# A change to a kernel

A Trainium2 kernel in raw Bass. Each change is traced through the code before it is run; then its result is given, and at the end why.

## The inputs

From the reference program:

~~~python
D_MODEL = 1024
BATCH = 1
SEQ = 256
DEPTH = 2
N_A_LAYERS = DEPTH // 2
N_B_LAYERS = DEPTH - N_A_LAYERS
D_FF = 4 * D_MODEL
NORM_EPS = 1e-6
RWKV_HEAD = 64
RWKV_HEADS = D_MODEL // RWKV_HEAD
D_DECAY_LORA = 64
D_AAA_LORA = 64
D_GATE_LORA = 160
GN_EPS = 64e-5
NSA_HEADS = 16
NSA_GROUPS = 4
NSA_HPG = NSA_HEADS // NSA_GROUPS
HEAD_DIM = 64
CMP_LEN = 32
CMP_STRIDE = 16
CMP_RATIO = CMP_LEN // CMP_STRIDE
SLC_LEN = 64
SLC_RATIO = SLC_LEN // CMP_STRIDE
TOP_N = 16
WINDOW = 512
PHI_HIDDEN = 128
Q_BLOCK = 64
N_KV_SLOTS = 6
FORCED_SCORE = 1e4
NEG_INF = -1e30
kernel_name = 'hybrid_rwkv7_nsa_yoco'
~~~

The reference program's inputs, by name, type and shape:

~~~text
x: float32 [1, 256, 1024]
c: float32 [1, 1024]
ada_w: float32 [2, 1024, 6144]
ada_b: float32 [2, 6144]
norm_g: float32 [2, 4, 1024]
mlp_up: float32 [2, 1024, 4096]
mlp_down: float32 [2, 4096, 1024]
rw_mu: float32 [1, 6, 1024]
rw_r: float32 [1, 1024, 1024]
rw_k: float32 [1, 1024, 1024]
rw_v: float32 [1, 1024, 1024]
rw_o: float32 [1, 1024, 1024]
rw_w0: float32 [1, 1024]
rw_wa: float32 [1, 1024, 64]
rw_wb: float32 [1, 64, 1024]
rw_a0: float32 [1, 1024]
rw_aa: float32 [1, 1024, 64]
rw_ab: float32 [1, 64, 1024]
rw_ga: float32 [1, 1024, 160]
rw_gb: float32 [1, 160, 1024]
rw_kk: float32 [1, 1024]
rw_ka: float32 [1, 1024]
rw_rk: float32 [1, 16, 64]
rw_lng: float32 [1, 1024]
rw_lnb: float32 [1, 1024]
kv_norm_g: float32 [1024]
kv_ada_w: float32 [1024, 2048]
kv_ada_b: float32 [2048]
kv_w: float32 [1024, 1536]
cmp_pos_k: float32 [32, 64]
cmp_pos_v: float32 [32, 64]
cmp_k_w1: float32 [2048, 128]
cmp_k_w2: float32 [128, 64]
cmp_v_w1: float32 [2048, 128]
cmp_v_w2: float32 [128, 64]
nsa_wqg: float32 [1, 1024, 1072]
nsa_wo: float32 [1, 1024, 1024]
~~~

## The kernel

This version passes the check below. Parts that the changes do not touch are left out, as marked.

~~~python
import numpy as np
import concourse.bass as bass
from concourse import mybir
from contextlib import ExitStack
F32 = mybir.dt.float32
F32R = mybir.dt.float32r
BF16 = mybir.dt.bfloat16
ALU = mybir.AluOpType
ACT = mybir.ActivationFunctionType
AX = mybir.AxisListType
P = 128
D = 1024
S = 256
DFF = 4096
KC = D // P
TB = S // P
H = 16
N = 64
NCH = S // N
G = 4
NCMP = 15
RING = 4
# ... lines 23 to 28 left out
class Tally:
    def __init__(self, sem):
        self.sem, self.n = sem, 0
    def next(self, k=1):
        self.n += k
        return self.n
class Steps:
    def __init__(self, eng, sem):
        self.eng, self.own = eng, Tally(sem)
    def do(self, ins):
        ins.then_inc(self.own.sem, 1)
        self.eng.wait_ge(self.own.sem, self.own.next())
    def tell(self, ins, tally):
        ins.then_inc(tally.sem, 1)
        self.eng.wait_ge(tally.sem, tally.next())
def hybrid_kernel(nc, A, out):
    ctx = ExitStack()
    with ctx:
        base = 16512
        def at(name, shape, dt, kb):
            return nc.alloc_sbuf_tensor_at(name, shape, dt, offset=base + int(kb * KB))
        def sem(name):
            return ctx.enter_context(nc.semaphore(name))
        raw = [at(f"raw{i}", [P, 2048], F32, 8 * i) for i in range(RING)]
        whi = [at(f"whi{i}", [P, 4, 512], F32R, 32 + 8 * i) for i in range(RING)]
        wlo = [at(f"wlo{i}", [P, 4, 512], F32R, 8 * i) for i in range(RING)]
        R = 64
        hF = at("hF", [P, KC, S], F32, R)
        xxF = at("xxF", [P, KC, S], F32, R + 8)
        xm = [at("xm0", [P, KC, S], F32, R + 32), at("xm1", [P, KC, S], F32, R + 112.5)]
        prkF = at("prkF", [P, KC, S], F32, R + 16)
        xhi = [at("xhi0", [P, KC, S], F32R, R + 24), at("xhi1", [P, KC, S], F32R, R + 104.5)]
        xlo = [at("xlo0", [P, KC, S], F32R, R + 32), at("xlo1", [P, KC, S], F32R, R + 112.5)]
# ... lines 62 to 64 left out
        kF = at("kF", [P, KC, S], F32, R + 64)
# ... lines 66 to 69 left out
        krF = at("krF", [P, NCH, KC, 2, N], F32, R + 104.5)
        bk = at("bk", [P, NCH, KC, P], F32, R)
        kaF = at("kaF", [P, KC, S], F32, R + 88)
# ... lines 73 to 79 stand in the diff
        waa = at("waa", [P, KC, 2, 64], F32, R + 96.5)
        waam = at("waam", [P, KC, 2, 64], F32, R + 100.5)
        wab = at("wab", [P, D], F32, 184.5)
# ... lines 83 to 87 left out
        gb1 = at("gb1", [P, D], F32, 192.5)
        acc = at("acc", [P, D], F32, 184.5)
        gt = [at(f"gt{i}", [P, D], F32, 188.5 + 4 * i) for i in range(2)]
        indt = at("indt", [P, D], F32, 196.5)
        C0 = 200.5
        ident = at("ident", [P, P], F32, C0)
        ones = at("ones", [P, P], F32, C0 + .5)
        centre = at("centre", [P, P], F32, C0 + 1)
        ind = at("ind", [P, KC, H], F32, C0 + 1.5)
# ... lines 97 to 103 stand in the diff
        pairs = at("pairs", [P, P], F32, C0 + 3.25)
        parity = at("parity", [P, P], F32, C0 + 6.75)
        own16 = at("own16", [H, KC], F32, C0 + 7.25)
        vec = at("vec", [P, 192], F32, C0 + 6)
        ps = ctx.enter_context(nc.psum_tensor("ps", [P, 8, 512], F32))
# ... lines 109 to 115 stand in the diff
        V = {n: vec[:, 8 * i:8 * i + 8] for i, n in enumerate(names)}
        ss, std, rstd = (vec[:, 72 + 2 * i:74 + 2 * i] for i in range(3))
        epsc = vec[:, 78:79]
        ssa = vec[:, 184:186]
# ... lines 120 to 129 stand in the diff
        s_ws = sem("weight_parts_used")
        s_ada = sem("ada_piece_used")
        late_in = [sem(f"late_ada_loaded{i}") for i in range(LATE_RING)]
        s_late = sem("late_ada_piece_used")
        c_act, c_dve, c_pool = sem("act_step"), sem("dve_step"), sem("pool_step")
        s_pt_ps, s_pt, s_sig_c = sem("params_transposed"), sem("params_copied"), sem("sigmoid_c")
        s_xhat, s_xT, s_h = sem("xhat"), sem("xhat_transposed"), sem("h_ready")
# ... lines 137 to 142 stand in the diff
        s_xhi, s_xlo = sem("x_high_part"), sem("x_low_part")
        s_proj_ev = sem("projection_half_copied")
# ... lines 145 to 167 left out
        W_AT = [p for p, x in enumerate(stream) if x[0] == "W"]
        A_AT = [p for p, x in enumerate(stream) if x[0] == "A"]
# ... lines 170 to 279 left out
        n_cf, n_pr = sem("prob_factors"), [sem(f"probs_block{i}") for i in range(TB)]
# ... lines 281 to 292 left out
        def place_feed_forward(layer):
# ... lines 294 to 298 left out
            last = [x for pair_ in zip(down(6), down(7)) for x in pair_]
# ... lines 300 to 315 left out
        def loaded(eng, p):
            eng.wait_ge(raw_in[p % RING], 16 * (p // RING + 1))
# ... lines 318 to 328 stand in the diff
                if p >= RING:
# ... lines 330 to 335 stand in the diff
                sp.dma_start(raw[p % RING][:, :].rearrange("p (k n) -> p k n", **shape), src)\
                  .then_inc(raw_in[p % RING], 16)
                used.append((kind, a if kind == "A" else w))
                if kind == "W" and w in LATE_AFTER:
                    n = LATE_AFTER[w]
                    if n == 0:
                        sp.wait_ge(n_z, NCH)
                    if n == 28:
                        sp.wait_ge(n_zlo, NCH + 3)
                    if n >= LATE_RING:
                        sp.wait_ge(s_late, n - LATE_RING + 1)
# ... lines 347 to 371 stand in the diff
                                      pattern=pattern, channel_multiplier=by))
# ... lines 373 to 384 stand in the diff
            for e in range(2):
                rows = slice(64 * e, 64 * e + 64)
# ... lines 387 to 393 left out
            st.do(g.memset(tri[:, :, :], 1.0))
            for e in range(2):
# ... lines 396 to 416 stand in the diff
            zeroed = Tally(s_zeroed)
            pool.wait_ge(s_bk, NCH)
            st.do(g.memset(qb[1][:, :, :, :], 0.0))
            pool.wait_ge(s_ws, 10)
# ... lines 421 to 430 left out
            pool.wait_ge(s_ws, 11)
# ... lines 432 to 435 left out
            def level_blocks(c, h, level):
                js = slice(4 * h, 4 * h + 4)
# ... lines 438 to 445 left out
            def begin_step(c, h):
                js = slice(4 * h, 4 * h + 4)
# ... lines 448 to 453 left out
            def level_step(c, h, level):
                if level >= 3:
                    pool.wait_ge(s_z_ps[h], 5 * c + level - 2)
# ... lines 457 to 470 left out
            def norm_row(dst, layer, which):
                pool.dma_start(dst[:, :], A["norm_g"][layer, which:which + 1, :].to_broadcast([P, D])).then_inc(n_nrow, 16)
            pool.wait_ge(s_cols, 3)
            norm_row(nrow[0], 0, 1)
            pool.wait_ge(s_bkt, 2 * NCH)
            pool.dma_start(xr[:, :, :], A["x"][0].rearrange("(b p) n -> p b n", p=P)).then_inc(n_xr, 16)
# ... lines 477 to 479 left out
            for n, (_, bias, part) in enumerate(late_parts[0:7]):
                pool.dma_start(acc7[0:1, D * n:D * n + D], bias[D * part:D * part + D].unsqueeze(0)).then_inc(n_acc5, 16)
# ... lines 482 to 486 left out
            pool.dma_start(gt[1][0:1, :], A["ada_b"][1:2, 4 * D:5 * D]).then_inc(n_acc5, 16)
            mk = Tally(n_masks)
            pool.wait_ge(n_gate_ps, 3)
            pool.dma_start(wg[:, :, :], A["nsa_wqg"][0, :, D:D + 48].rearrange("(k p) n -> p k n", p=P)).then_inc(n_wg, 16)
            for i, (a, b) in enumerate((("cmp_k_w1", "cmp_k_w2"), ("cmp_v_w1", "cmp_v_w2"))):
                pool.dma_start(w1[i][:, :, :], A[a].rearrange("(p r) n -> r p n", r=P)).then_inc(n_w1, 16)
                for n in range(2 - i):
                    dst = w2[1][:, :] if i else w2[0][:, n, :]
                    pool.dma_start(dst, A[b][:, :]).then_inc(n_w1, 16)
# ... lines 496 to 527 left out
            st.do(g.memset(acc_g[:, :], 0.0))
            pool.dma_start(acc_g[0:1, :], A["ada_b"][1:2, 5 * D:6 * D]).then_inc(n_acc5, 16)
# ... lines 530 to 535 stand in the diff
            act.dma_start(rows2[0:64, :], A["norm_g"].rearrange("l n (k p) -> (l n k) p", p=P)).then_inc(s_rows, 16)
# ... lines 537 to 546 stand in the diff
                if q >= RING:
                    act.wait_ge(s_ws, q - RING + 1)
                ks = slice(0, 4) if part is None else slice(2 * part, 2 * part + 2)
# ... lines 550 to 571 stand in the diff
                sc.activation(xhi[i][:, js, :], xm[i][:, js, :], ACT.Copy).then_inc(s_xhi, 1)
            def projected(n, dst):
                act.wait_ge(s_ws, 2 * n + 2)
                sc.activation(dst, bank(2 * (n % 2), 2), ACT.Copy).then_inc(s_proj_ev, 1)
            def outer_sigmoid(n, dst, c0):
                act.wait_ge(s_l2, n)
                for j in range(KC):
                    ins = sc.activation(dst[:, j, :], ps[:, 4 + j // 2, (j % 2) * S:(j % 2) * S + S],
# ... lines 580 to 596 stand in the diff
            act.wait_ge(s_cum, 1)
            sc.activation(sgF[:, :, :], cumF[:, :, :], ACT.Exp, scale=-DECAY).then_inc(s_dec, 1)
            act.wait_ge(s_dec, 1)
            sc.activation(cumF[:, :, :], cumF[:, :, :], ACT.Exp, scale=DECAY).then_inc(s_dec, 1)
            outer_sigmoid(2, aF, A0)
            projected(1, half(kF, 1))
            act.wait_ge(s_t2, 2)
            for j in range(KC):
                ins = sc.activation(kaF[:, j, :], aF[:, j, :], ACT.Identity, scale=pt1[:, KAC + j:KAC + j + 1],
                                    bias=V["omka"][:, j:j + 1])
            ins.then_inc(s_kaf, 1)
            weight_high(6)
            act.wait_ge(s_kk, KK_SCALED)
            sc.activation(gF[:, :, :], kkF[:, :, :], ACT.Square).then_inc(s_kks, 1)
# ... lines 611 to 618 stand in the diff
            weight_high(8)
            projected(2, half(tmpF, 0))
            weight_high(9)
            act.wait_ge(s_l2, 3)
            for i in range(4):
                ins = sc.activation(gF[:, 2 * i:2 * i + 2, :].rearrange("p j t -> p (j t)"), bank(4 + i), ACT.Copy)
# ... lines 625 to 632 left out
            def copy_step(c, h):
# ... lines 634 to 638 left out
                sc.activation(knr[par][rows, :, h, :, :].rearrange("p j a t -> p j (a t)"),
                              krF[rows, c, :, :, :].rearrange("p j a t -> p j (a t)"), ACT.Copy).then_inc(s_krc, 1)
            def turn_step(c, h):
                js = slice(4 * h, 4 * h + 4)
# ... lines 643 to 646 left out
            def values_step(c, h):
# ... lines 648 to 652 left out
                sc.activation(uv[par][rows, :, h, :], v, ACT.Copy).then_inc(s_v, 1)
# ... lines 654 to 658 left out
            def z_step(c, h, level):
                js = slice(4 * h, 4 * h + 4)
                act.wait_ge(s_z_ps[h], 5 * c + level + 1)
                sc.activation(zs[:, js, :].rearrange("p j t -> p (j t)"), bank(2 * h)[:, 0:256], ACT.Copy)\
                  .then_inc(s_zs[h], 1)
            def w_step(c):
                act.wait_ge(s_w_ps, c + 1)
                sc.activation(wc[:, :, :].rearrange("p j t -> p (j t)"), bank(6), ACT.Copy).then_inc(s_w, 1)
# ... lines 667 to 681 left out
            def y_step(c):
                act.wait_ge(s_y_ps, c + 1)
                sc.activation(yF[:, :, N * c:N * c + N], bank(7).rearrange("p (j t) -> p j t", j=KC),
                              ACT.Copy).then_inc(s_y, 1)
# ... lines 686 to 692 left out
            def variance_step(c):
                act.wait_ge(n_var_ps, c + 1)
                sc.activation(rs16[0:H, :], ps[0:H, 7, 0:N], ACT.Sqrt, scale=1.0 / N, bias=gnepsc[0:H, :]).then_inc(n_gstd, 1)
# ... lines 696 to 797 left out
            act.wait_ge(s_ws, kv0 + 2)
            sc.activation(kcF[:, :, :, :].rearrange("p a m t -> p (a m t)"), bank(0, 2), ACT.Copy).then_inc(n_kc, 1)
            weight_high(kv0 + 3)
            for br in range(2):
                weight_high(kv0 + 4 + 2 * br)
                act.wait_ge(s_ws, kv0 + 4 + 2 * br)
# ... lines 804 to 814 left out
            sc.activation(gateF[:, :], ps[0:48, 6, 0:S], ACT.Sigmoid).then_inc(n_gF, 1)
            def q_half(n):
                act.wait_ge(s_ws, q0 + 2 * n + 2)
                sc.activation(qT[:, 4 * n:4 * n + 4, :].rearrange("p j t -> p (j t)"), bank(4 * n, 2), ACT.Copy,
                              scale=N ** -0.5).then_inc(n_qT, 1)
# ... lines 820 to 823 left out
            sc.activation(hx[:, :, :], hx[:, :, :], ACT.Tanh, scale=GELU).then_inc(n_tanh, 1)
            q_half(1)
            def exps(u):
# ... lines 827 to 831 left out
                for n in range(4):
                    src = ps[:, 2 * (u % 2) + n // 2, keys * (n % 2):keys * (n % 2) + keys]
# ... lines 834 to 836 left out
            def o_high(part):
                units, j0, j1 = ((8, 0, 4), (14, 4, 7), (16, 7, 8))[part]
                act.wait_ge(n_o, units)
                sc.activation(ohi[:, j0:j1, :], oT[:, j0:j1, :], ACT.Copy).then_inc(n_zhi, 1)
# ... lines 841 to 850 left out
            def cmp_turned():
                act.wait_ge(n_pcT_ps, 1)
                sc.activation(pcT[:, :, :, :].rearrange("p b h q -> p (b h q)"), bank(6), ACT.Copy).then_inc(n_pcT, 1)
# ... lines 854 to 862 left out
            for b in range(TB):
                post_norm(b, 4, len(W_AT))
        @block.vector
        def _(v):
            st = Steps(v, c_dve)
            dv = nc.vector
# ... lines 869 to 881 stand in the diff
                    src, c = raw[A_AT[a] % RING][:, D * k:D * k + D], V["cs"][:, 2 * i + k:2 * i + k + 1]
                    if fresh and i == 0 and k == 0:
                        ins = dv.tensor_scalar(dst[:, :], src, c, None, ALU.mult)
                    else:
                        ins = dv.scalar_tensor_tensor(dst[:, :], src, c, dst[:, :], ALU.mult, ALU.add)
# ... lines 887 to 901 stand in the diff
                    st.tell(dv.scalar_tensor_tensor(dst, src, 1.0, norm, ALU.add, ALU.mult), T["cols"])
            def weight_low(q, part=None):
                v.wait_ge(s_hi, q + 1)
                i = W_AT[q] % RING
                ks = slice(0, 4) if part is None else slice(2 * part, 2 * part + 2)
# ... lines 907 to 931 stand in the diff
                    ins = dv.scalar_tensor_tensor(dst[:, j, :], xxF[:, j, :], pt1[:, m:m + 1], hF[:, j, :],
                                                  ALU.mult, ALU.add)
                    st.tell(ins, T["mix"]) if j == js[-1] else st.do(ins)
            def x_low(i, h):
                v.wait_ge(s_xhi, T["xlo"].n + 1)
                js = slice(4 * h, 4 * h + 4)
                st.tell(dv.tensor_tensor(xlo[i][:, js, :], xm[i][:, js, :], xhi[i][:, js, :].bitcast(F32), ALU.subtract),
                        T["xlo"])
            low_js, high_js = range(4), range(4, KC)
            chunked = lambda t, c: t[:, :, N * c:N * c + N]
            def bk_part(c, x, swap):
                for e in range(2):
                    rows, first = slice(64 * e, 64 * e + 64), 1 - e if swap else e
                    ins = dv.tensor_tensor(bk[rows, c, :, 64 * first:64 * first + 64], chunked(x, c)[rows],
                                           chunked(cumF, c)[rows], ALU.mult)
                    st.tell(ins, T["bk"]) if (e and not swap) else st.do(ins)
            def kr(c):
# ... lines 949 to 975 stand in the diff
            weight_low(4)
            v.wait_ge(s_dec, 1)
            st.do(dv.tensor_copy(PL, sgF[:, :, :].rearrange("p j (c t) -> p c j t", t=N)[:, :, :, N - 1]))
            weight_low(5)
# ... lines 980 to 983 left out
            v.wait_ge(s_ws, 4)
# ... lines 985 to 1028 left out
            def prep_step(c, h):
                js = slice(4 * h, 4 * h + 4)
                par = c % 2
                v.wait_ge(s_prep_ps, 2 * c + h + 1)
                for e in range(2):
                    own = slice(64 * e, 64 * e + 64)
                    ins = dv.tensor_copy(xt_[par][own, js, :], prepared(c, h)[own, :, e, 0, :])
                    st.tell(ins, T["xt"]) if e else st.do(ins)
            def mask_step(c, h, level):
# ... lines 1038 to 1043 stand in the diff
                v.wait_ge(s_prep_ps, 2 * c + h + 1)
                e = level
                own, other = slice(64 * e, 64 * e + 64), slice(64 * (1 - e), 64 * (1 - e) + 64)
                st.do(dv.tensor_tensor(
                    knr[par][other, js, e, :, :].rearrange("p j a t -> p j (a t)"),
# ... lines 1049 to 1054 left out
            def p_step(c, h, level):
                par = c % 2
                v.wait_ge(s_p_ps[h], 5 * c + level + 1)
# ... lines 1058 to 1184 left out
                        ins = dv.scalar_tensor_tensor(dst, late[a % LATE_RING][:, D * k:D * k + D], V["cs"][:, n:n + 1],
                                                      dst, ALU.mult, ALU.add)
                        st.tell(ins, T["late"]) if k else st.do(ins)
                def low(q):
                    weight_low(q)
                    if q in LATE_AFTER:
                        ada_late(LATE_AFTER[q])
# ... lines 1192 to 1309 left out
            def o_low(part):
                n, j0, j1 = ((NCH + 1, 0, 4), (NCH + 2, 4, 7), (NCH + 3, 7, 8))[part]
# ... lines 1312 to 1334 left out
            for b in range(TB):
                post_norm(b, gB[1], 4)
        @block.tensor
# ... lines 1338 to 1375 stand in the diff
                    ins = mm(ps[:, 4, 0:S], waam[:, k, :, :].rearrange("p i n -> p (i n)"), xxF[:, k, :], start=False,
                             stop=(k == KC - 1))
# ... lines 1378 to 1384 stand in the diff
                        ins = mm(ps[0:m1 - m0, b, 0:S], ga[:, k, m0:m1], tmpF[:, k, :], start=(k == 0), stop=(k == KC - 1))
                ins.then_inc(s_l1, 1)
# ... lines 1387 to 1400 left out
            def parts_ready(q):
                pe.wait_ge(s_hi, q + 1)
                pe.wait_ge(s_lo, q + 1)
            def weights_by_x(q, m_out, hi, lo, k0, first, last):
                parts_ready(q)
                b = W_AT[q] % RING
                for m, out_ in enumerate(m_out):
                    for k in range(4):
                        cols = slice(P * m, P * m + P)
                        mm(out_, whi[b][:, k, cols], hi[:, k0 + k, :], start=(first and k == 0 and m % 2 == 0),
                           stop=False, skip_group_check=True)
                        mm(out_, whi[b][:, k, cols], lo[:, k0 + k, :], start=False, stop=False, skip_group_check=True)
                        ins = mm(out_, wlo[b][:, k, cols], hi[:, k0 + k, :], start=False, stop=(last and k == 3),
# ... lines 1414 to 1437 stand in the diff
            ins.then_inc(s_kk_ps, 1)
            projection(5)
# ... lines 1440 to 1453 left out
            def features(q, cols0, m_out, hi, lo, k0, first):
                b = W_AT[q] % RING
                for m, out_ in enumerate(m_out):
                    cols = slice(cols0 + P * m, cols0 + P * m + P)
                    for k in range(4):
# ... lines 1459 to 1461 left out
                        ins = mm(out_, wlo[b][:, k, cols], hi[:, k0 + k, :], start=False, stop=False,
                                 skip_group_check=True)
                return ins
            def token_block(q, t, cols, out_, hi, lo, k0, first, ks=range(4)):
                b, rows = W_AT[q] % RING, slice(P * t, P * t + P)
                for k in ks:
                    mm(out_, hi[:, k0 + k, rows], whi[b][:, k, cols], start=(first and k == 0), stop=False,
                       skip_group_check=True)
                    mm(out_, lo[:, k0 + k, rows], whi[b][:, k, cols], start=False, stop=False,
                       skip_group_check=True)
                    ins = mm(out_, hi[:, k0 + k, rows], wlo[b][:, k, cols], start=False, stop=False,
                             skip_group_check=True)
                return ins
            def tokens(q, cols, outs, hi, lo, k0, first):
                for t, out_ in enumerate(outs):
                    ins = token_block(q, t, cols, out_, hi, lo, k0, first(t))
# ... lines 1478 to 1480 left out
            def gate_row(src, b0):
                for n in range(2):
# ... lines 1483 to 1488 stand in the diff
                js = range(4 * h, 4 * h + 4)
                mine = [(j, e) for j in js for e in range(2)]
                if h == 0:
                    pe.wait_ge(s_bk, c + 1)
                    pe.wait_ge(s_kr, c + 1)
                    if c:
# ... lines 1495 to 1497 left out
                        if c == 3:
                            pe.wait_ge(s_cols, 3)
# ... lines 1500 to 1506 left out
            def turn_step(c, h):
                js = range(4 * h, 4 * h + 4)
# ... lines 1509 to 1526 left out
            def cols_step(c):
                pe.wait_ge(s_ada, 12 + 4 * c)
                pe.wait_ge(s_v, 2 * c + 6)
                ada_columns(gt[1] if c else acc, 4, 0)
            def start_step(c, h):
                js = range(4 * h, 4 * h + 4)
# ... lines 1533 to 1545 left out
            def z_step(c, h, level):
# ... lines 1547 to 1549 left out
                pe.wait_ge(s_xc[h], 5 * c + level + 1)
                if level:
                    pe.wait_ge(s_tt[h], 5 * c + level)
# ... lines 1553 to 1559 left out
            def p_step(c, h, level):
                par = c % 2
                js = range(4 * h, 4 * h + 4)
                pe.wait_ge(s_zs[h], 5 * c + level + 1)
# ... lines 1564 to 1914 left out
~~~

## The check

Each version is built for the chip and then run in the instruction-level simulator with its race detector on. The run must end, and the outputs must be finite and agree with the reference within bounds. A version can fail by a data race, a semaphore race, a deadlock, NaN or inf, wrong values, a read of memory that it has not written, or a refusal by the build. The simulator fills memory that was never written with NaN and refuses most reads of bytes that still belong to an earlier tile.

## Change 1, to the kernel above

~~~diff
--- before.py
+++ after.py
@@ -73,7 +73,9 @@
         xt = at("xt", [P, TB, D], F32, R + 80)
         junk = at("junk", [P, D], F32, R + 88)
         acc1 = at("acc1", [P, D], F32, R + 92)
-        rows1 = at("rows1", [120, P], F32, R + 40)
+        rows1 = at("rows1", [112, P], F32, R + 40)
+        crow = at("crow", [8, P], F32, R + 41.5)
+        csx = at("csx", [P, N], F32, R + 16)
         rows2 = at("rows2", [112, P], F32, R + 40.5)
         rows3 = at("rows3", [48, P], F32, R + 41)
         scanmask = at("scanmask", [P, KC * S], F32, R + 88)
@@ -97,7 +99,7 @@
         tri = at("tri", [P, 2, N], BF16, C0 + 2)
         lm = at("lm", [P, 6, N], BF16, C0 + 2.25)
         idc = at("idc", [P, N], F32, C0 + 3)
-        pt1 = at("pt1", [P, 120], F32, C0 + 3.75)
+        pt1 = at("pt1", [P, 112], F32, C0 + 3.75)
         pt2 = at("pt2", [P, 112], F32, C0 + 4.25)
         pt3 = at("pt3", [P, 48], F32, C0 + 4.75)
         s16 = at("s16", [P, S], F32, C0 + 5)
@@ -109,7 +111,7 @@
         def bank(b, n=1):
             return ps[:, b:b + n, :].rearrange("p b c -> p (b c)")
         MU = {n: 8 * i for i, n in enumerate("rwkvag")}
-        W0, A0, KKC, KAC, RKC, LNG, LNB, KVG, CC = range(48, 120, 8)
+        W0, A0, KKC, KAC, RKC, LNG, LNB, KVG = range(48, 112, 8)
         NG = 0
         KVB, POSK, POSV = 64, 80, 96
         names = ["gm", "sh", "omka", "cs", "neg", "gm2", "sh2", "gmkv", "shkv"]
@@ -120,10 +122,11 @@
         gnepsc = vec[:, 79:80]
         PL = vec[:, 80:112].rearrange("p (c j) -> p c j", j=KC)
         s_rows = sem("rows_loaded")
-        s_x = sem("x_loaded")
+        s_x, s_crow = sem("x_loaded"), sem("c_loaded")
         s_lora, s_lora_out = sem("lora_inner_weights_loaded"), sem("lora_outer_weights_loaded")
         s_gate_bias = sem("gate_bias_loaded")
         s_const = sem("constants_made")
+        IDENT_ONES, ZEROS, SCANMASK, HEAD_TABLES, ALL_MADE = 1, 2, 3, 4, 5
         raw_in = [sem(f"raw_loaded{i}") for i in range(RING)]
         s_hi = sem("weight_high_part")
         s_lo = sem("weight_low_part")
@@ -137,6 +140,7 @@
         s_ss = sem("rms_std")
         s_rstd = sem("rms_rstd")
         s_cols_ps, s_cols = sem("ada_columns_psum"), sem("ada_columns")
+        SLABS = 2
         s_hA, s_mix = sem("h_upper_half_ready"), sem("mix_ready")
         s_l1, s_t1 = sem("lora_inner_psum"), sem("lora_inner")
         s_l2, s_t2 = sem("lora_outer_psum"), sem("lora_outer")
@@ -318,11 +322,7 @@
         @block.sync
         def _(sp):
             col = lambda a: a.rearrange("(k p) -> k p", p=P)
-            for n, at_row in (("c", CC), ("rw_w0", W0), ("rw_a0", A0), ("rw_kk", KKC)):
-                sp.dma_start(rows1[at_row:at_row + 8, :], col(A[n][0])).then_inc(s_rows, 16)
-            sp.dma_start(rows1[KVG:KVG + 8, :], col(A["kv_norm_g"])).then_inc(s_rows, 16)
-            sp.dma_start(rows1[RKC:RKC + 8, :], A["rw_rk"][0].rearrange("(j e) n -> j (e n)", e=2)).then_inc(s_rows, 16)
-            sp.dma_start(rows3[:, :], col(A["ada_b"][0])).then_inc(s_rows, 16)
+            sp.dma_start(crow[:, :], col(A["c"][0])).then_inc(s_crow, 16)
             used = []
             w = a = 0
             for p, (kind, src) in enumerate(stream):
@@ -330,6 +330,8 @@
                     k, n = used[p - RING]
                     if k == "A":
                         sp.wait_ge(s_ada, n + 1)
+                        if n in (3, 7):
+                            sp.wait_ge(s_cols_ps, 1 if n == 3 else 3)
                     else:
                         sp.wait_ge(s_ws, n + 1)
                 shape = dict(k=2 if kind == "A" else 4)
@@ -347,25 +349,33 @@
                     sp.dma_start(late[n % LATE_RING][:, :].rearrange("p (k n) -> p k n", k=2), late_pieces[n][1])\
                       .then_inc(late_in[n % LATE_RING], 16)
                 a, w = a + (kind == "A"), w + (kind == "W")
+                if p == RING - 1:
+                    for n, at_row in (("rw_w0", W0), ("rw_a0", A0), ("rw_kk", KKC)):
+                        sp.dma_start(rows1[at_row:at_row + 8, :], col(A[n][0])).then_inc(s_rows, 16)
+                    sp.dma_start(rows1[KVG:KVG + 8, :], col(A["kv_norm_g"])).then_inc(s_rows, 16)
+                    sp.dma_start(rows1[RKC:RKC + 8, :], A["rw_rk"][0].rearrange("(j e) n -> j (e n)", e=2)).then_inc(s_rows, 16)
+                    sp.dma_start(rows3[:, :], col(A["ada_b"][0])).then_inc(s_rows, 16)
                 if p == 8:
                     for i, n in enumerate(("rw_wa", "rw_aa")):
                         sp.dma_start(waa[:, :, i, :], A[n][0].rearrange("(k p) n -> p k n", p=P)).then_inc(s_lora, 16)
                 if p == 9:
-                    sp.wait_ge(s_cols_ps, 1)
+                    sp.wait_ge(s_cols_ps, 2)
                     for i, n in enumerate(("rw_wb", "rw_ab")):
                         sp.dma_start(wab[64 * i:64 * i + 64, :], A[n][0]).then_inc(s_lora_out, 16)
                 if p == 10:
                     sp.dma_start(ga[:, :, :], A["rw_ga"][0].rearrange("(k p) n -> p k n", p=P)).then_inc(s_lora_out, 16)
-                    sp.wait_ge(s_const, 1)
+                    sp.wait_ge(s_const, ZEROS)
                     sp.dma_start(gb0[:, :], A["rw_gb"][0, 0:P, :]).then_inc(s_lora_out, 16)
                     sp.dma_start(gb1[0:32, :], A["rw_gb"][0, P:160, :]).then_inc(s_lora_out, 16)
             for b in range(TB):
                 sp.wait_ge(n_x, 7 + b)
                 sp.dma_start(out[0, P * b:P * b + P, :], xr[:, b, :]).then_inc(n_out, 16)
             sp.wait_ge(n_out, 16 * TB)
+        POOL_LOW = 3
         @block.gpsimd
         def _(pool):
             st = Steps(pool, c_pool)
+            wlow = Tally(s_lo)
             g = nc.gpsimd
             def select(view, base, pattern, by, op=ALU.is_ge, fill=0.0):
                 st.do(g.affine_select(out=view, in_=view, compare_op=op, fill=fill, base=base,
@@ -373,12 +383,12 @@
             st.do(g.memset(ident[:, :], 0.0))
             select(ident[:, :], 0, [[-1, P]], 1, ALU.not_equal, 1.0)
             st.do(g.memset(epsc, 1e-6))
+            cst = Tally(s_const)
+            st.tell(g.memset(ones[:, :], 1.0), cst)
             st.do(g.memset(gnepsc, 64e-5))
             st.do(g.memset(s16[:, :], 0.0))
             st.do(g.memset(tg1[:, :], 0.0))
-            st.do(g.memset(gb1[:, :], 0.0))
-            cst = Tally(s_const)
-            st.tell(g.memset(ones[:, :], 1.0), cst)
+            st.tell(g.memset(gb1[:, :], 0.0), cst)
             st.do(g.memset(ind[:, :, :], 0.0))
             st.do(g.memset(centre[:, :], 0.0))
             st.do(g.memset(pairs[:, :], 0.0))
@@ -396,21 +406,34 @@
                 for i in range(2):
                     select(tri[64 * e:64 * e + 64, i, :], i - 1, [[1, N]], -1)
             st.do(g.memset(lm[:, :, :], 0.0))
-            for level in range(6):
+            def level_mask(level):
                 b = 1 << level
                 for e in range(2):
                     v = lm[64 * e:64 * e + 64, level, :].rearrange("p (u a w) -> p u a w", a=2, w=b)[:, :, 1, :]
                     st.do(g.memset(v, -1.0))
                     select(v, 0, [[-2 * b, 32 // b], [0, b]], 1)
                     select(v, b - 1, [[2 * b, 32 // b], [0, b]], -1)
+            for level in range(4):
+                level_mask(level)
+            def weight_low(q):
+                pool.wait_ge(s_hi, q + 1)
+                i = W_AT[q] % RING
+                st.tell(g.tensor_tensor(wlo[i][:, :, :], raw[i][:, :].rearrange("p (k n) -> p k n", k=4),
+                                        whi[i][:, :, :].bitcast(F32), ALU.subtract), wlow)
+            for q in range(POOL_LOW):
+                weight_low(q)
+            pool.wait_ge(s_cols, 2)
+            st.do(g.memset(scanmask[:, :], 1.0))
+            st.tell(g.memset(scanmask[:, :].rearrange("p (u t) -> p u t", t=N)[:, :, 0:1], 0.0), cst)
+            g.memset(vec[:, 112:113], 0.0).then_inc(s_const, 1)
+            cst.next()
+            for level in range(4, 6):
+                level_mask(level)
             st.do(g.memset(idc[:, :], 0.0))
             for e in range(2):
                 select(idc[64 * e:64 * e + 64, :], 0, [[-1, N]], 1, ALU.not_equal, 1.0)
             cst.next()
-            g.memset(vec[:, 112:113], 0.0).then_inc(s_const, 1)
-            pool.wait_ge(s_cols, 2)
-            st.do(g.memset(scanmask[:, :], 1.0))
-            st.tell(g.memset(scanmask[:, :].rearrange("p (u t) -> p u t", t=N)[:, :, 0:1], 0.0), cst)
+            g.memset(vec[:, 113:114], 0.0).then_inc(s_const, 1)
             pool.wait_ge(s_l2, 3)
             st.do(g.memset(gt[0][:, :], 0.0))
             pool.dma_start(gt[0][0:1, :], A["ada_b"][0:1, 2 * D:3 * D]).then_inc(s_gate_bias, 16)
@@ -530,6 +553,13 @@
         @block.scalar
         def _(act):
             col = lambda a: a.rearrange("(k p) -> k p", p=P)
+            st = Steps(act, c_act)
+            sc = nc.scalar
+            act.dma_start(xt[:, :, :], A["x"][0].rearrange("(b p) n -> p b n", p=P)).then_inc(s_x, 16)
+            act.wait_ge(c_dve, 1)
+            st.do(sc.activation(std, std, ACT.Sigmoid))
+            act.wait_ge(s_pt_ps, 1)
+            sc.activation(V["neg"], ps[:, 6, 0:8], ACT.Sigmoid).then_inc(s_sig_c, 1)
             act.dma_start(rows1[0:48, :], A["rw_mu"][0].rearrange("i (k p) -> (i k) p", p=P)).then_inc(s_rows, 16)
             for n, at_row in (("rw_ka", KAC), ("rw_lng", LNG), ("rw_lnb", LNB)):
                 act.dma_start(rows1[at_row:at_row + 8, :], col(A[n][0])).then_inc(s_rows, 16)
@@ -537,10 +567,9 @@
             act.dma_start(rows2[KVB:KVB + 16, :], col(A["kv_ada_b"])).then_inc(s_rows, 16)
             act.dma_start(rows2[POSK:POSK + 16, :], A["cmp_pos_k"].rearrange("(a b) d -> a (b d)", b=2)).then_inc(s_rows, 16)
             act.dma_start(rows2[POSV:POSV + 16, :], A["cmp_pos_v"].rearrange("(a b) d -> a (b d)", b=2)).then_inc(s_rows, 16)
-            act.dma_start(xt[:, :, :], A["x"][0].rearrange("(b p) n -> p b n", p=P)).then_inc(s_x, 16)
-            act.wait_ge(s_const, 1)
-            st = Steps(act, c_act)
-            sc = nc.scalar
+            act.wait_ge(s_const, IDENT_ONES)
+            act.wait_ge(c_dve, 2)
+            sc.activation(csx[:, :], ones[:, 0:N], ACT.Copy, scale=V["cs"][:, 7:8]).then_inc(s_sig_c, 1)
             def weight_high(q, part=None):
                 i = W_AT[q] % RING
                 loaded(act, W_AT[q])
@@ -550,22 +579,27 @@
                 ins = sc.activation(whi[i][:, ks, :], raw[i][:, :].rearrange("p (k n) -> p k n", k=4)[:, ks, :], ACT.Copy)
                 if part != 0:
                     ins.then_inc(s_hi, 1)
-            act.wait_ge(s_pt, 1)
-            sc.activation(V["neg"], pt1[:, CC:CC + 8], ACT.Sigmoid).then_inc(s_sig_c, 1)
             act.wait_ge(s_x, 16)
             for b in range(TB):
                 st.do(sc.activation(junk[:, :], xt[:, b, :], ACT.Square, accum_out=ss[:, b:b + 1]))
             sc.activation(std, ss, ACT.Sqrt, scale=1.0 / D, bias=epsc).then_inc(s_ss, 1)
+            act.wait_ge(s_pt_ps, 2)
+            sc.activation(pt1[:, :], ps[:, 7, 0:112], ACT.Copy).then_inc(s_pt, 1)
+            sc.activation(pt2[:, :], ps[:, 7, 128:240], ACT.Copy)
+            sc.activation(pt3[:, :], ps[:, 7, 256:304], ACT.Copy).then_inc(s_pt, 1)
             act.wait_ge(s_rstd, 1)
             for b in range(TB):
                 sc.activation(xt[:, b, :], xt[:, b, :], ACT.Copy, scale=rstd[:, b:b + 1]).then_inc(s_xhat, 1)
             weight_high(0)
-            act.wait_ge(s_cols, 2)
-            act.wait_ge(s_xT, 1)
-            for j in range(4, KC):
-                ins = sc.activation(hF[:, j, :], ps[:, j // 2, (j % 2) * S:(j % 2) * S + S], ACT.Identity,
-                                    scale=V["gm"][:, j:j + 1], bias=V["sh"][:, j:j + 1])
-            ins.then_inc(s_hA, 1)
+            def h_chunk(j):
+                if j == 1:
+                    act.wait_ge(s_cols, 2)
+                    act.wait_ge(s_xT, 1)
+                sc.activation(hF[:, j, :], ps[:, 2 + j // 2, (j % 2) * S:(j % 2) * S + S], ACT.Identity,
+                              scale=V["gm"][:, j:j + 1], bias=V["sh"][:, j:j + 1]).then_inc(s_hA, 1)
+            def x_high_chunk(j):
+                act.wait_ge(s_mix, j + 1)
+                sc.activation(xhi[0][:, j, :], xm[0][:, j, :], ACT.Copy).then_inc(s_xhi, 1)
             def x_high(i, h, mixes):
                 act.wait_ge(s_mix, mixes)
                 js = slice(4 * h, 4 * h + 4)
@@ -580,17 +614,19 @@
                                         ACT.Sigmoid, bias=pt1[:, c0 + j:c0 + j + 1])
                 ins.then_inc(s_t2, 1)
             half = lambda t, h: t[:, 4 * h:4 * h + 4, :].rearrange("p j t -> p (j t)")
-            x_high(0, 0, 1)
+            h_chunk(1); h_chunk(2); x_high_chunk(0); h_chunk(3); x_high_chunk(1); h_chunk(4); h_chunk(5)
+            x_high_chunk(2); h_chunk(6); h_chunk(7); x_high_chunk(3)
             weight_high(1)
-            x_high(0, 1, 2)
+            for j in range(4, KC):
+                x_high_chunk(j)
             weight_high(2)
+            x_high(1, 0, 9)
+            x_high(1, 1, 10)
             act.wait_ge(s_l1, 1)
             sc.activation(twa[0:64, :], ps[0:64, 4, 0:S], ACT.Tanh)
             sc.activation(twa[64:128, :], ps[64:128, 4, 0:S], ACT.Copy).then_inc(s_t1, 1)
+            projected(0, half(kF, 0))
             weight_high(3)
-            x_high(1, 0, 3)
-            x_high(1, 1, 4)
-            projected(0, half(kF, 0))
             outer_sigmoid(1, sgF, W0)
             weight_high(4)
             weight_high(5)
@@ -611,8 +647,8 @@
             act.wait_ge(s_l1, 2)
             sc.activation(tg0[:, :], ps[:, 4, 0:S], ACT.Sigmoid)
             sc.activation(tg1[0:32, :], ps[0:32, 5, 0:S], ACT.Sigmoid).then_inc(s_t1, 1)
-            x_high(0, 0, 6)
-            x_high(0, 1, 7)
+            x_high(0, 0, 12)
+            x_high(0, 1, 13)
             weight_high(7)
             act.wait_ge(s_kk_ps, KK_SUMMED)
             sc.activation(s16[0:H, :], ps[0:H, 6, 0:S], ACT.Sqrt).then_inc(s_kks, 1)
@@ -869,13 +905,9 @@
             T = {n: Tally(s) for n, s in dict(pt=s_pt, rstd=s_rstd, h=s_h, cols=s_cols, mix=s_mix,
                  ada=s_ada, wlo=s_lo, cum=s_cum, kk=s_kk,
                  bk=s_bk, kr=s_kr, knr=s_knr, st=s_st).items()}
-            v.wait_ge(s_pt_ps, 1)
-            st.tell(dv.tensor_copy(pt1[:, :], ps[:, 7, 0:120]), T["pt"])
-            st.do(dv.tensor_copy(pt2[:, :], ps[:, 7, 128:240]))
-            st.tell(dv.tensor_copy(pt3[:, :], ps[:, 7, 256:304]), T["pt"])
+            st.do(dv.memset(std, 1.0))
             v.wait_ge(s_sig_c, 1)
-            st.do(dv.tensor_tensor(V["cs"], V["neg"], pt1[:, CC:CC + 8], ALU.mult))
-            st.do(dv.tensor_scalar(V["omka"], pt1[:, KAC:KAC + 8], -1.0, 1.0, ALU.mult, ALU.add))
+            st.do(dv.tensor_tensor(V["cs"], V["neg"], ps[:, 6, 0:8], ALU.mult))
             def ada_piece(a, dst, i, fresh, parts=range(2)):
                 loaded(v, A_AT[a])
                 for k in parts:
@@ -887,15 +919,17 @@
                     st.tell(ins, T["ada"]) if k else st.do(ins)
             def column(b, n):
                 return ps[:, b, 128 * n:128 * n + 8]
+            def spread_column(b):
+                return ps[:, b, :].rearrange("p (j n) -> p j n", n=N)[:, :, 0]
             def shift_cols(src, bias, dst):
-                v.wait_ge(s_cols_ps, T["cols"].n + 1)
+                v.wait_ge(s_cols_ps, (T["cols"].n + 1) * 2 if T["cols"].n < 2 else T["cols"].n + 1 + SLABS)
                 st.tell(dv.tensor_tensor(dst, src, bias, ALU.add), T["cols"])
             def scale_cols(src, bias, norm, dst):
-                v.wait_ge(s_cols_ps, T["cols"].n + 1)
+                v.wait_ge(s_cols_ps, (T["cols"].n + 1) * 2 if T["cols"].n < 2 else T["cols"].n + 1 + SLABS)
                 st.do(dv.tensor_tensor(dst, src, bias, ALU.add))
                 st.tell(dv.scalar_tensor_tensor(dst, dst, 1.0, norm, ALU.add, ALU.mult), T["cols"])
             def biased_cols(src, norm, dst, last):
-                v.wait_ge(s_cols_ps, last)
+                v.wait_ge(s_cols_ps, last + SLABS)
                 if norm is None:
                     st.tell(dv.tensor_copy(dst, src), T["cols"])
                 else:
@@ -907,25 +941,40 @@
                 ins = dv.tensor_tensor(wlo[i][:, ks, :], raw[i][:, :].rearrange("p (k n) -> p k n", k=4)[:, ks, :],
                                        whi[i][:, ks, :].bitcast(F32), ALU.subtract)
                 st.do(ins) if part == 0 else st.tell(ins, T["wlo"])
-            for i in range(4):
-                ada_piece(i, acc, i, True)
+            for i in range(8):
+                if i % 4 < 3:
+                    ada_piece(i, acc1 if i > 3 else acc, i % 4, True)
+                else:
+                    loaded(v, A_AT[i])
+                    into = acc1 if i > 3 else acc
+                    st.tell(dv.scalar_tensor_tensor(into[:, :], raw[A_AT[i] % RING][:, 0:D], V["cs"][:, 6:7], into[:, :],
+                                                    ALU.mult, ALU.add), T["ada"])
                 if i == 2:
                     v.wait_ge(s_ss, 1)
                     st.tell(dv.reciprocal(rstd, std), T["rstd"])
-            for i in range(4):
-                ada_piece(4 + i, acc1, i, True)
-            shift_cols(column(6, 0), pt3[:, 0:8], V["sh"])
-            weight_low(0)
-            scale_cols(column(4, 0), pt3[:, 8:16], pt2[:, 0:8], V["gm"])
+            v.wait_ge(s_pt, 2)
+            shift_cols(spread_column(6), pt3[:, 0:8], V["sh"])
+            st.do(dv.tensor_scalar(V["omka"], pt1[:, KAC:KAC + 8], -1.0, 1.0, ALU.mult, ALU.add))
+            scale_cols(spread_column(7), pt3[:, 8:16], pt2[:, 0:8], V["gm"])
             T.update({n: Tally(s_) for n, s_ in dict(xlo=s_xlo).items()})
             v.wait_ge(s_xT, 1)
-            for j in range(4):
-                st.do(dv.tensor_scalar(hF[:, j, :], ps[:, j // 2, (j % 2) * S:(j % 2) * S + S],
-                                       V["gm"][:, j:j + 1], V["sh"][:, j:j + 1], ALU.mult, ALU.add))
-            def shifted(h):
-                js = slice(4 * h, 4 * h + 4)
+            st.tell(dv.tensor_scalar(hF[:, 0, :], ps[:, 2, 0:S], V["gm"][:, 0:1], V["sh"][:, 0:1], ALU.mult, ALU.add), T["h"])
+            def mixed_chunks(j0, j1):
+                js = slice(j0, j1)
+                if j0:
+                    v.wait_ge(s_hA, j1 - 1)
                 st.do(dv.tensor_tensor(xxF[:, js, 1:S], hF[:, js, 0:S - 1], hF[:, js, 1:S], ALU.subtract))
-                st.tell(dv.tensor_scalar(xxF[:, js, 0:1], hF[:, js, 0:1], -1.0, None, ALU.mult), T["h"])
+                first = dv.tensor_scalar(xxF[:, js, 0:1], hF[:, js, 0:1], -1.0, None, ALU.mult)
+                st.tell(first, T["h"]) if j1 == KC else st.do(first)
+                for j in range(j0, j1):
+                    m = MU["k"] + j
+                    st.tell(dv.scalar_tensor_tensor(xm[0][:, j, :], xxF[:, j, :], pt1[:, m:m + 1], hF[:, j, :], ALU.mult, ALU.add),
+                            T["mix"])
+            def low_chunks(j0, j1):
+                for j in range(j0, j1):
+                    v.wait_ge(s_xhi, j + 1)
+                    st.tell(dv.tensor_tensor(xlo[0][:, j, :], xm[0][:, j, :], xhi[0][:, j, :].bitcast(F32), ALU.subtract),
+                            T["xlo"])
             def mix(which, dst, js):
                 for j in js:
                     m = MU[which] + j
@@ -949,27 +998,22 @@
                 st.do(dv.tensor_tensor(krF[:, c, :, 1, :], chunked(tmpF, c), chunked(sgF, c), ALU.mult))
                 st.do(dv.tensor_tensor(krF[:, c, :, 0, 1:N], chunked(kkF, c)[:, :, 1:N], chunked(sgF, c)[:, :, 0:N - 1], ALU.mult))
                 st.tell(dv.tensor_copy(krF[:, c, :, 0, 0:1], chunked(kkF, c)[:, :, 0:1]), T["kr"])
-            shifted(0)
-            mix("k", xm[0], low_js)
-            x_low(0, 0)
-            v.wait_ge(s_hA, 1)
-            shifted(1)
-            mix("k", xm[0], high_js)
+            mixed_chunks(0, 1); mixed_chunks(1, 2); low_chunks(0, 1); mixed_chunks(2, 4); low_chunks(1, 2)
+            mixed_chunks(4, 6); low_chunks(2, 4); mixed_chunks(6, 8); low_chunks(4, 8)
             v.wait_ge(s_lora, 16 * 2)
             for i, n in enumerate("wa"):
                 ins = dv.tensor_tensor(waam[:, :, i, :], waa[:, :, i, :],
                                        pt1[:, MU[n]:MU[n] + 8].unsqueeze(2).to_broadcast([P, KC, 64]), ALU.mult)
                 st.tell(ins, T["h"]) if i else st.do(ins)
-            x_low(0, 1)
-            weight_low(1)
             mix("r", xm[1], low_js)
             mix("r", xm[1], high_js)
-            weight_low(2)
             x_low(1, 0)
             x_low(1, 1)
+            v.wait_ge(s_lo, POOL_LOW)
+            T["wlo"].next(POOL_LOW)
             weight_low(3)
             mix("g", tmpF, range(KC))
-            v.wait_ge(s_const, 3)
+            v.wait_ge(s_const, SCANMASK)
             v.wait_ge(s_t2, 1)
             st.tell(dv.tensor_tensor_scan(cumF[:, :, :].rearrange("p j t -> p (j t)"), scanmask[:, :],
                                           sgF[:, :, :].rearrange("p j t -> p (j t)"), 0.0, ALU.mult, ALU.add), T["cum"])
@@ -1038,6 +1082,7 @@
                 js = slice(4 * h, 4 * h + 4)
                 par = c % 2
                 if c == 0:
+                    v.wait_ge(s_const, ALL_MADE)
                     v.wait_ge(s_zeroed, 1)
                 if c >= 2:
                     v.wait_ge(s_y_ps, c - 1)
@@ -1338,38 +1383,48 @@
         def _(pe):
             mm = nc.tensor.matmul
             tr = nc.tensor.transpose
-            pe.wait_ge(s_const, 1)
-            pe.wait_ge(s_rows, 16 * 15)
-            tr(ps[:, 7, 0:120], rows1[:, :], ident[0:120, 0:120])
+            pe.wait_ge(s_const, IDENT_ONES)
+            pe.wait_ge(s_crow, 16)
+            tr(ps[:, 6, 0:8], crow[:, :], ident[0:8, 0:8]).then_inc(s_pt_ps, 1)
+            pe.wait_ge(s_rows, 16 * 14)
+            tr(ps[:, 7, 0:112], rows1[:, :], ident[0:112, 0:112])
             tr(ps[:, 7, 128:240], rows2[:, :], ident[0:112, 0:112])
             tr(ps[:, 7, 256:304], rows3[:, :], ident[0:48, 0:48]).then_inc(s_pt_ps, 1)
-            for b in range(TB):
-                pe.wait_ge(s_xhat, b + 1)
-                for j in range(KC):
-                    at_ = (j % 2) * S + P * b
-                    ins = tr(ps[:, j // 2, at_:at_ + P], xt[:, b, P * j:P * j + P], ident[:, :])
-            ins.then_inc(s_xT, 1)
             def ada_columns(src, b, n):
                 for j in range(KC):
                     at_ = 128 * n + j
                     ins = mm(ps[:, b, at_:at_ + 112], src[:, P * j:P * j + P], ones[:, 0:112], start=True, stop=True)
                 ins.then_inc(s_cols_ps, 1)
+            def slab_columns(a, b):
+                loaded(pe, A_AT[a])
+                for j in range(KC):
+                    ins = mm(ps[:, b, N * j:N * j + N], raw[A_AT[a] % RING][:, D + P * j:D + P * j + P], csx[:, :],
+                             start=(j == 0), stop=False, skip_group_check=True)
+                ins.then_inc(s_cols_ps, 1)
+            def summed_columns(src, b):
+                for j in range(KC):
+                    ins = mm(ps[:, b, N * j:N * j + N], src[:, P * j:P * j + P], ones[:, 0:N], start=False, stop=True,
+                             skip_group_check=True)
+                ins.then_inc(s_cols_ps, 1)
             def busy(count):
                 for _ in range(count):
-                    mm(ps[:, 7, :], ident[:, :], xt[:, 0, 0:512], start=True, stop=True)
+                    mm(ps[:, 0, :], ident[:, :], xt[:, 0, 0:512], start=True, stop=True)
+            pe.wait_ge(s_sig_c, 2)
+            slab_columns(3, 6)
+            pe.wait_ge(s_ada, 4)
+            summed_columns(acc, 6)
+            for b in range(TB):
+                pe.wait_ge(s_xhat, b + 1)
+                for j in range(KC):
+                    at_ = (j % 2) * S + P * b
+                    ins = tr(ps[:, 2 + j // 2, at_:at_ + P], xt[:, b, P * j:P * j + P], ident[:, :])
+            ins.then_inc(s_xT, 1)
+            busy(4)
             pe.wait_ge(s_pt, 2)
-            pe.wait_ge(s_ada, 4)
-            ada_columns(acc, 6, 0)
-            busy(5)
+            slab_columns(7, 7)
             pe.wait_ge(s_ada, 8)
-            ada_columns(acc1, 4, 0)
-            busy(4)
-            pe.wait_ge(s_lora, 16 * 2)
-            pe.wait_ge(s_cols, 2)
-            pe.wait_ge(s_hA, 1)
-            pe.wait_ge(s_h, 1)
-            for k in range(KC):
-                mm(ps[:, 4, 0:S], waa[:, k, :, :].rearrange("p i n -> p (i n)"), hF[:, k, :], start=(k == 0), stop=False)
+            summed_columns(acc1, 7)
+            busy(3)
             def lora_inner():
                 pe.wait_ge(s_h, 3)
                 for k in range(KC):
@@ -1378,7 +1433,7 @@
                 ins.then_inc(s_l1, 1)
             def gate_inner():
                 pe.wait_ge(s_t2, 2)
-                pe.wait_ge(s_mix, 5)
+                pe.wait_ge(s_mix, 11)
                 pe.wait_ge(s_lora_out, 16 * 5)
                 for b, m0, m1 in ((4, 0, P), (5, P, 160)):
                     for k in range(KC):
@@ -1414,24 +1469,58 @@
                                  skip_group_check=True)
                 ins.then_inc(s_ws, 1)
                 return ins
+            def first_projection(q):
+                b = W_AT[q] % RING
+                outs = [ps[:, m // 2, (m % 2) * S:(m % 2) * S + S] for m in range(4)]
+                cols = [slice(P * m, P * m + P) for m in range(4)]
+                pe.wait_ge(s_hi, q + 1)
+                def high(k):
+                    pe.wait_ge(s_xhi, 4 * q + k + 1)
+                    for m in range(4):
+                        mm(outs[m], whi[b][:, k, cols[m]], xhi[0][:, 4 * q + k, :], start=(q == 0 and k == 0 and m % 2 == 0),
+                           stop=False, skip_group_check=True)
+                def low(k):
+                    pe.wait_ge(s_xlo, 4 * q + k + 1)
+                    for m in range(4):
+                        mm(outs[m], whi[b][:, k, cols[m]], xlo[0][:, 4 * q + k, :], start=False, stop=False, skip_group_check=True)
+                high(0); high(1); low(0); high(2); low(1); high(3); low(2); low(3)
+                pe.wait_ge(s_lo, q + 1)
+                for m in range(4):
+                    for k in range(4):
+                        ins = mm(outs[m], wlo[b][:, k, cols[m]], xhi[0][:, 4 * q + k, :], start=False, stop=(q == 1 and k == 3),
+                                 skip_group_check=True)
+                ins.then_inc(s_ws, 1)
+            def low_rank_begun():
+                pe.wait_ge(s_lora, 16 * 2)
+                pe.wait_ge(s_cols, 2)
+                pe.wait_ge(s_hA, KC - 1)
+                pe.wait_ge(s_h, 1)
+                for k in range(KC):
+                    mm(ps[:, 4, 0:S], waa[:, k, :, :].rearrange("p i n -> p (i n)"), hF[:, k, :], start=(k == 0), stop=False)
             def projection(q):
                 n, kh = q // 2, q % 2
                 i = n // 2
-                pe.wait_ge(s_xhi, 2 * i + kh + 1)
-                pe.wait_ge(s_xlo, 2 * i + kh + 1)
+                if i == 1:
+                    pe.wait_ge(s_xhi, KC + kh + 1)
+                    pe.wait_ge(s_xlo, KC + kh + 1)
+                else:
+                    pe.wait_ge(s_xhi, KC + 2 + kh + 1)
+                    pe.wait_ge(s_xlo, KC + 2 + kh + 1)
                 if n >= 2 and kh == 0:
                     pe.wait_ge(s_proj_ev, n - 1)
                 outs = [ps[:, 2 * (n % 2) + m // 2, (m % 2) * S:(m % 2) * S + S] for m in range(4)]
                 weights_by_x(q, outs, xhi[i % 2], xlo[i % 2], 4 * kh, kh == 0, kh == 1)
-            projection(0)
+            first_projection(0)
+            low_rank_begun()
+            first_projection(1)
             lora_inner()
-            projection(1)
+            projection(2)
             low_rank(0)
-            projection(2)
+            projection(3)
             low_rank(1)
-            projection(3)
             gate_inner()
             projection(4)
+            pe.wait_ge(s_const, HEAD_TABLES)
             pe.wait_ge(s_kks, KK_SQUARED)
             for j in range(KC):
                 ins = mm(ps[0:H, 6, 0:S], ind[:, j, :], gF[:, j, :], start=(j == 0), stop=(j == KC - 1))
@@ -1483,6 +1572,7 @@
                     ins = mm(ps[:, b0 + n, :], ones[:, :], src[:, 512 * n:512 * n + 512], start=True, stop=True)
                 ins.then_inc(n_gate_ps, 1)
             heads = [(j, e) for j in range(KC) for e in range(2)]
+            pe.wait_ge(s_const, ALL_MADE)
             pe.wait_ge(s_kk, RK_DONE)
             pe.wait_ge(s_t2, 3)
             def prep_step(c, h):
~~~

### Trace

1. Hunks, in order.
   - `rows1` and `pt1` shrink to 112; `crow` (R+41.5) and `csx` (R+16) are new; `CC` goes.
   - `s_crow`, five names for `s_const` levels, and `SLABS = 2`.
   - Sync: c loads first, the other rows after p = 3, extra `s_cols_ps` waits for pieces 3 and 7.
   - Pool: `s_const` told in five steps; `weight_low` for q = 0, 1, 2 on `s_lo`.
   - ACT: x load first, sigmoid from PSUM bank 6, `csx`, parameter copies, `h_chunk`, `x_high_chunk`, new `s_mix` numbers.
   - DVE: `cs` from bank 6, half of pieces 3 and 7, spread columns, chunked mixes and low parts.
   - PE: crow transpose, slab columns in banks 6 and 7, x transposed into banks 2 to 5, `first_projection`, new counts in `projection`.

2. Row loads. Sync issues 3 + 1 + 1 + 1 = 6 on `s_rows`. ACT issues mu, three columns and four into `rows2`, 8 in all. The sum 14 meets `pe.wait_ge(s_rows, 16 * 14)`. `range(48, 112, 8)` gives 8 values for 8 names, so rows 48 to 111 are all written.

3. Start-up cycle? ACT holds its row DMAs behind `act.wait_ge(s_pt_ps, 1)`. PE raises that after `s_const` 1 and `s_crow`, before its own wait for the rows. ACT's `c_dve` 1 comes from `dv.memset(std, 1.0)`, and `c_dve` 2 from the `cs` product, which needs only `s_sig_c` 1. No cycle. `std` is written by DVE before ACT's sigmoid reads it.

4. `s_const`. `ones` gives 1, `gb1` 2, scanmask 3, vec column 112 gives 4, column 113 gives 5. `cst.next()` beside each untold memset keeps the tally in step. `ind` precedes level 4 and `idc` precedes level 5. DVE waits for `ALL_MADE` in `mask_step`, PE before `prep_step`. The printed users are covered. Whether column 113 serves a left-out line cannot be seen.

5. Slabs. PE's four increments on `s_cols_ps` are slab 1, sum 2, slab 3, sum 4. DVE waits `(0+1)*2 = 2`, then 4, then n + 1 + 2 from n = 2. Ring slot 3 is read by DVE and PE, and is released by `s_ada` 4 together with `s_cols_ps` 1. In bank 6 the j = 0 matmul has start and the other seven have not; by the Trainium skill's PSUM page the first clears the bank's bits, the rest overwrite their own columns, and `summed_columns` then adds. Bank 6 was last read by DVE for `cs`, which ACT awaits through `c_dve` 2 before `s_sig_c` 2. Bank 7 was read by the three ACT copies, closed by `pe.wait_ge(s_pt, 2)`. The column arithmetic holds.

6. Low parts. Pool subtracts in place in raw and wlo after `s_hi`. DVE waits `s_lo` 3, advances its tally by 3 and only then increments. Increments from the two engines are ordered.

7. Bank 2. DVE reads `ps[:, 2, 0:S]` for chunk 0 and ACT reads `ps[:, 2, S:2S]` for chunk 1. ACT waits `s_cols` 2 and `s_xT` 1, both reached before the DVE read starts, so nothing orders the two. The PSUM page of the Trainium skill says two engines' reads of one bank and quadrant collide, even at disjoint columns. That is a possible bank conflict; whether the check treats two reads so is not settled by the code.

8. Mix and high-part counts. `mixed_chunks` tells `s_mix` eight times, r brings it to 10, g to 11, the next pair to 12 and 13. ACT waits 9, 10 and 12, 13; PE's `gate_inner` waits 11. These agree. `s_xhi` gets 8 from the chunks, 9 and 10 from `x_high(1, 0, 9)` and `x_high(1, 1, 10)`, then 11 and 12 from `x_high(0, 0, 12)` and `x_high(0, 1, 13)`.

9. Which projection waits for which? In `projection`, `n, kh = q // 2, q % 2` and `i = n // 2`. For q = 0, 1 the new function serves, with waits `4 * q + k + 1` from 1 to 8. For q = 2: n = 1, kh = 0, i = 0. The test `if i == 1` fails, so the else branch runs `pe.wait_ge(s_xhi, KC + 2 + kh + 1)`, that is 8 + 2 + 0 + 1 = 11. For q = 3 it is 12. For q = 4 to 7, i = 1 gives 9 and 10. For q = 8, i = 2 gives 11, as meant. The former formula `2 * i + kh + 1` gave 1 and 2 for q = 2, 3. The else branch therefore also catches i = 0, whose operand `xhi[0]` was already complete at 8.

10. Can `s_xhi` reach 11 while PE stands at projection(2)? The eleventh increment is ACT's `x_high(0, 0, 12)`. On ACT's queue it follows `outer_sigmoid(1, sgF, W0)`, which waits `s_l2` 1, and `projected(1, half(kF, 1))`, which waits `s_ws` 2*1 + 2 = 4. PE's order is `first_projection(0)`, `low_rank_begun()`, `first_projection(1)`, `lora_inner()`, `projection(2)`, `low_rank(0)`, `projection(3)`. With PE at projection(2), `s_ws` is 2: one from each first projection. Values 3 and 4 come from projections 2 and 3 themselves.

11. Another source? The printed increments of `s_xhi` are in `x_high_chunk` and `x_high`, both on ACT, and each call is printed in ACT's order. The body of `low_rank` is left out, but the `s_ws` wait suffices without it. `s_xlo` has the same fault: DVE cannot make its eleventh low part before the eleventh high part. So PE waits for ACT, and ACT for PE, on every schedule.

12. Does anything before this prevent reaching it? `first_projection` needs `s_hi` 1 and 2, the chunks, and `s_lo` from Pool. ACT reaches `weight_high(1)` after four chunks and `weight_high(2)` after all eight, needing no later PE work. PE does reach `projection(2)`.

13. Weighing. The unordered reads of bank 2 in step 7 are possible trouble that depends on how two reads are judged. The cycle in steps 9 and 10 holds for every timing: PE wants `s_xhi` 11 with only 10 available, while ACT wants `s_ws` 4 with only 2 available. The run is expected to stop there.

Verdict before the run: it deadlocks (chance of passing: 3 in 100).

### Result

The version failed with a data race.

~~~text
PsumBankConflict: PSUM bank conflict (core 0): DVE READ(ps) and the earlier Activation READ(ps) both use PSUM bank 2, partitions 0-31, and nothing orders them: the earlier instruction is Activation instruction #22 and engine DVE is only synchronized with Activation instructions through #20.
Prior Instruction I-1067 : ACT Activation wait:S[xhat_transposed]>=1 out=[dt.float32@hF_61_set+256:[[2048, 128], [1, 256]]] in=[dt.float32@ps_set+1280:[[4096, 128], [1, 256]], dt.float32@vec_117_set+9:[[192, 128], [1, 1]], dt.float32@vec_117_set+1:[[192, 128], [1, 1]], 0] func=ActivationFunctionType.Identity  update:S[h_upper_half_ready]++1
Current Instruction I-2169 : DVE TensorScalarPtr wait:S[xhat_transposed]>=1 out=[dt.float32@hF_61_set:[[2048, 128], [1, 256]]] in=[dt.float32@ps_set+1024:[[4096, 128], [1, 256]], dt.float32@vec_117_set:[[192, 128], [1, 1]], dt.float32@vec_117_set+8:[[192, 128], [1, 1]]] op0=AluOpType.mult reverse0=False op1=AluOpType.add reverse1=False apply_transpose=False is_tensor_scalar_addr=False is_scalar_tensor_tensor=False is_tensor_tensor_scan=False negate_second_output=False  update:S[h_ready]++1
~~~

## Trying a fix

Step 7 found this: DVE's read of `ps[:, 2, 0:S]` (I-2169) against Activation #22's read at `ps_set+1280` (I-1067), with DVE synchronized only through #20. `h_chunk(1)` must wait for `s_h` 1. Steps 9 to 11's cycle at `projection(2)` is mended too.

~~~diff
--- before.py
+++ after.py
@@ -596,4 +596,5 @@
                     act.wait_ge(s_cols, 2)
                     act.wait_ge(s_xT, 1)
+                    act.wait_ge(s_h, 1)
                 sc.activation(hF[:, j, :], ps[:, 2 + j // 2, (j % 2) * S:(j % 2) * S + S], ACT.Identity,
                               scale=V["gm"][:, j:j + 1], bias=V["sh"][:, j:j + 1]).then_inc(s_hA, 1)
@@ -1504,5 +1505,5 @@
                     pe.wait_ge(s_xhi, KC + kh + 1)
                     pe.wait_ge(s_xlo, KC + kh + 1)
-                else:
+                elif i == 2:
                     pe.wait_ge(s_xhi, KC + 2 + kh + 1)
                     pe.wait_ge(s_xlo, KC + 2 + kh + 1)
~~~

DVE raises `s_h` to 1 with chunk 0 itself, before any wait on `s_hA`, so the added wait orders the two bank 2 reads without a cycle. Projections 2 and 3 need no new wait: `first_projection` already waited for all eight high and low chunks. Then `s_ws` can reach 4 before high part 11. The remaining risk is a further hidden fault in left-out bodies such as `low_rank`, or in Pool's unawaited `s_const` increments. Chance of passing: 70 in 100.

The patched version passed the check.

The run confirms that ordering ACT's chunk 1 after DVE's chunk 0 clears the bank 2 report and that the whole patch ends with right values; the patched version was not run on a chip. The patch cures the fault and gives up only the overlap of these reads. A DVE wait for `s_hA` 1 before chunk 0 would order them too. No run had the added `s_h` wait without the `elif i == 2:` hunk, so the deadlock rests on recounting.

## Why change 1 failed

The deciding rule is on the Trainium skill's PSUM page: two engines on one bank and quadrant at once collide, reads against reads and disjoint columns included. The check applies it as a lack of ordering.

The kernel before the change split at j = 4, so DVE had banks 0 and 1, ACT banks 2 and 3.

A chip run would be harmed if the reads overlap: the same page reports `PSUM_COLLISION` and wrong data.

The trace in hindsight. Step 7 found the exact pair and cited the right rule, then set it aside: "whether the check treats two reads so is not settled by the code". The page it cited says reads against reads are included, and the check faults such a pair when nothing orders it, so the absence of any wait between the two sufficed.

Step 13 then called this "possible trouble" and ranked the later cycle above it. The missing order holds on every schedule, and the reads come first: ACT's `h_chunk(1)` and DVE's chunk 0 precede the mixes that `first_projection` needs, hence `projection(2)`.

The cycle of steps 9 to 11 recounts correctly. ACT would stop even earlier than `projected(1, ...)`, at `outer_sigmoid(1, sgF, W0)`, if `s_l2` is first raised in `low_rank(0)`, which follows `projection(2)` on PE. The body of `low_rank` is left out, so this place is inferred; the cycle stands without it.

To carry over. When a change moves a PSUM region and splits its readout between ScalarE and VectorE, compute the bank of every chunk that each engine reads. The check faults two engines' reads in one bank and quadrant that nothing orders, even at disjoint columns; on a chip they collide if they overlap in time. Rank such a pair by when it executes against any later deadlock.
